# A change to a kernel

A Trainium2 kernel in raw Bass. Each change is traced through the code before it is run; then its result is given, and at the end why.

## The inputs

From the reference program:

~~~python
D_MODEL = 1024
BATCH = 1
SEQ = 256
DEPTH = 2
N_MEM = 256
RMS_EPS = 1e-6
N_SUBNORMS = 6
ML_HEADS = 4
ML_QK_DIM = D_MODEL // 2 // ML_HEADS
ML_V_DIM = D_MODEL // ML_HEADS
ML_CHUNK = 64
ML_GATE_CAP = 15.0
ML_IN_WIDTH = 2 * ML_HEADS * ML_QK_DIM + 2 * D_MODEL + 2 * ML_HEADS
SB_HEADS = 16
SB_HEAD_DIM = D_MODEL // SB_HEADS
SB_BLOCK = 128
XA_HEADS = 4
XA_HEAD_DIM = D_MODEL // XA_HEADS
D_FF = -(-8 * D_MODEL // (3 * 256)) * 256
N_ML_LAYERS = (DEPTH + 1) // 2
N_SB_LAYERS = DEPTH // 2
DEPTH_2 = 1
CHUNK = 64
Q_BLOCK = 128
EPS = 1e-6
HG_HEADS = 4
HG_DK = 128
HG_DV = 128
HG_WIDTH = HG_HEADS * HG_DK
FOX_HEADS = 8
FOX_DH = 64
FOX_WIDTH = FOX_HEADS * FOX_DH
MEM_HEADS = 4
MEM_DH = 128
MEM_WIDTH = MEM_HEADS * MEM_DH
N_BRANCH = 3
D_FF_2 = 2816
CONV_W = 3
IN_SPLITS = (HG_WIDTH, HG_WIDTH, HG_WIDTH, HG_WIDTH,
             FOX_WIDTH, FOX_WIDTH, FOX_WIDTH, FOX_HEADS,
             MEM_WIDTH, N_BRANCH * D_MODEL)
_drawn_inputs = setup_inputs
def setup_inputs(seed=0):
    out = dict(first_inputs(seed))
    for name, value in second_inputs(seed + 1).items():
        if name != "x":
            out[name + "_2"] = value
    return out
def setup_inputs(seed=0):
    import zlib
    import numpy as np
    out = dict(_drawn_inputs(seed))
    spreads = {}
    factors = {'ml_head_gain': 2.983,
     'mem_2': 2.677,
     'norm_mix_g_2': 8.0,
     'norm_mem_g_2': 8.0,
     'hgrn_lb_logits_2': 8.0,
     'hgrn_norm_g_2': 8.0,
     'fox_f_bias_2': 8.0,
     'fox_q_norm_g_2': 8.0,
     'fox_k_norm_g_2': 8.0,
     'mem_q_norm_g_2': 8.0,
     'mem_k_norm_g_2': 8.0,
     'norm_ffn_g_2': 8.0,
     'ffn_conv_b_2': 27.442}
    for name, (base, spread) in spreads.items():
        noise = np.random.default_rng([zlib.crc32(name.encode()), seed]).standard_normal(out[name].shape)
        drawn = base * np.exp(spread * noise) if base else spread * noise
        out[name] = __import__('jax').numpy.asarray(drawn.astype(out[name].dtype))
    for name, factor in factors.items():
        out[name] = (out[name] * factor).astype(out[name].dtype)
    return out
~~~

## The kernel

This version passes the check below. Parts that the changes do not touch are left out, as marked.

~~~python
from contextlib import ExitStack
import concourse.bass as bass
from concourse import mybir
ALU = mybir.AluOpType
ACT = mybir.ActivationFunctionType
AX = mybir.AxisListType
F32 = mybir.dt.float32
BF16 = mybir.dt.bfloat16
F32R = mybir.dt.float32r
U8 = mybir.dt.uint8
EPS = 1e-6
BIG = -1.0e30
D = 1024
NT = 2
FF = 2816
FT = FF // 128
NJ = FT // 2
NRAW = 3
NSP = 4
NAMES = """
K_act K_dve V_act V_dve act_step constants dve_step f_act f_cols f_conv f_first f_gate f_hi f_lo f_prod
f_tap2 f_up fb_in fx_e fx_m fx_p fx_pa fx_pd fx_s fx_t fx_v g1_in g2_in g3_in gains gains_T gate gb_in h_A
h_A01m h_cp h_d h_e h_f h_m1 h_m2 h_n h_o h_q h_r h_sq h_z half_sq heads_T hi_pool heads_a heads_d heads_n hg_act
hn_r hn_sq hn_ss ho_r ho_sq ho_ss lg_zero lo_first m2_act m2_dve mT_T mT_hi mT_lo m_T m_hi m_lo m_r m_sq m_x
# ... lines 25 to 31 stand in the diff
        "constants": (("mhalf", 1), ("ident", 1), ("identb", 1), ("sel", 2), ("masks", 3), ("ones", 2), ("levels", 1), ("v_ones",
        1), ("am0", 1)),
        "ml_act": (("mlq1", 1), ("ml_ig", 1), ("ml_fg", 1), ("ml_lf", 1), ("mlk1", 1), ("ml_em", 1), ("lb_exp", 1)),
# ... lines 35 to 47 left out
        self.n, self.of, self.raw, self.hi, self.lo = n, of, raw, hi, lo
# ... lines 49 to 51 left out
        self.both = both
class Chunk:
    def __init__(self, n, src, view, pieces, tm_no, cut):
        self.n, self.src, self.view, self.pieces, self.tm_no, self.cut = n, src, view, pieces, tm_no, cut
        self.end = pieces[-1].n + 1
# ... lines 57 to 64 left out
def build_program(nc, I, out):
    ctx = ExitStack()
    with ctx:
        def sb(name, shape, dt=F32):
            return ctx.enter_context(nc.sbuf_tensor(name, shape, dt))
        ps = ctx.enter_context(nc.psum_tensor("ps", [128, 8, 512], F32))
        raw = sb("raw", [128, NRAW, 2048])
        whi = sb("whi", [128, NSP, 1024], F32R)
        wlo = sb("wlo", [128, NSP, 1024], F32R)
        xr = sb("xr", [128, NT, D])
        xn = sb("xn", [128, NT, D])
# ... lines 76 to 88 left out
        mhalf = sb("mhalf", [128, 8])
# ... lines 90 to 98 left out
        def stat(n):
            o = taken[0]
            taken[0] += n
            return st[:, o:o + n]
# ... lines 103 to 125 left out
        C = {}
        order = []
        pieces = []
# ... lines 129 to 220 left out
        for name, c in (("hi", 1024), ("hg", 1536), ("fq", 2048), ("fk", 2560)):
# ... lines 222 to 229 left out
            tm_block(name, I[nm][0], c)
        out_block("mo", I["w_out_2"][0])
# ... lines 232 to 238 stand in the diff
        before = {}
        for name, steps in SHARED.items():
# ... lines 241 to 243 left out
                n += times
        def at(name, n):
# ... lines 246 to 251 stand in the diff
        hn_st = [stats(n) for n in (8, 8, 4, 4)]
        xa_st = [[(stat(2), stat(2), stat(2), stat(2)) for _ in range(4)] for _ in range(3)]
        fx_st = [(stat(8), stat(8), stat(8)) for _ in range(2)]
        junk, acol, emc, fcc, gq8 = stat(8), stat(16), stat(16), stat(16), stat(1)
        den_st = [(stat(4), stat(4), stat(4)) for _ in range(NT)]
        lb_mx, lb_e, lb_sum, lb, oml = stat(4), stat(8), stat(4), stat(4), stat(4)
# ... lines 258 to 265 left out
        xq = [reg(512 * i, 512).rearrange("p (k t) -> p k t", k=2) for i in range(3)]
# ... lines 267 to 285 left out
        hi = reg(6656, 1024).rearrange("p (t d) -> p t d", t=2)
# ... lines 287 to 302 left out
        def sig(i, t):
            return grow[:, i, 512 * t:512 * t + 512] if i < 4 else xn[:, t, 512 * (i - 4):512 * (i - 4) + 512]
# ... lines 305 to 307 left out
            return x.rearrange("p (b h l) -> p b h l", h=2, l=L)[:, :, 0, :]
        def half_bank(k, banks):
# ... lines 310 to 315 stand in the diff
                for i in range(2):
                    fm_piece(name, X, bank, i)
            def fm_piece(name, X, bank, i):
                p = C[name].pieces[i]
# ... lines 320 to 322 left out
                else:
                    pe.wait_ge(S["w_lo"], p.n + 1)
                for k in range(8):
# ... lines 326 to 328 left out
                    pe.matmul(o, p.hi[:, k, :], X.h[:, k, :], start=k == 0, stop=False)
# ... lines 330 to 332 left out
            def wide(p, X, bank):
                pe.wait_ge(S["w_lo"], p.n + 1)
                for k in range(8):
# ... lines 336 to 338 left out
                    for part in ("hi", "lo") if k == 0 else ("lo", "hi"):
                        if part == "hi":
                            m = pe.matmul(two(ps[:, bank, :]), p.hi[:, k, :], XT2[:, k, :, :], start=k == 0, stop=k == 7)
                        else:
                            pe.matmul(ps[:, bank, 0:256], p.lo[:, k, :], X.h[:, k, :], start=False, stop=False)
                m.then_inc(S["w_used"], 1)
            def first_hi(n, t, ks, after):
                r = slice(128 * t, 128 * t + 128)
                for k in ks:
                    if after:
                        pe.wait_ge(S["n_lo"], 56 + 8 * t + k + 1)
                    for i in n:
# ... lines 351 to 357 stand in the diff
            def first_lo(i):
                p = first[i]
                pe.wait_ge(S["w_lo"], p.n + 1)
                for k in range(8):
                    m = pe.matmul(ps[:, i, 0:256], p.lo[:, k, :], XTh[:, k, :], start=False, stop=k == 7)
                m.then_inc(S["w_used"], 1)
            def tm(name, X, k0, K, banks, second=None):
                for t in range(NT):
                    if t and second:
                        pe.wait_ge(*at(*second))
                    tm_tile(name, X, k0, K, banks[t], t)
            def tm_tile(name, X, k0, K, bank, t):
# ... lines 370 to 373 left out
                if not t:
                    m.then_inc(S["tm_first"], 1)
            def tm_piece(name, X, k0, K, bank, t, i):
                o, p = ps[:, bank, :], C[name].pieces[i]
                r = slice(128 * t, 128 * t + 128)
                if not t:
                    pe.wait_ge(S["w_lo"], p.n + 1)
# ... lines 381 to 389 left out
            def gate_rows(name, X, bank):
                p, = C[name].pieces
                o = ps[:, bank, 0:256]
                pe.wait_ge(S["w_lo"], p.n + 1)
# ... lines 394 to 443 left out
            def cross_attention(l, X, between):
# ... lines 445 to 452 left out
                def head_scores(h):
# ... lines 454 to 456 left out
                    else:
                        pe.wait_ge(S["xe"], 4 * l + h - 1)
                    pe.wait_ge(S["xq"], 4 * l + h + 1)
# ... lines 460 to 479 left out
                fm_piece(f"xq{l}_3", X, 3, 1)
# ... lines 481 to 489 left out
                head_part(1, 1, 1)
                out_chunk(f"xo{l}_", 2, O)
# ... lines 492 to 513 stand in the diff
                        p = pp[i]
                        if not t:
                            pe.wait_ge(S["w_lo"], p.n + 1)
# ... lines 517 to 525 stand in the diff
                            m.then_inc(S["f_first"], 1)
                for j in range(NJ):
                    if f == 2 and j == 0:
                        continue
                    if j >= (2 if f == 2 else 1):
                        pe.wait_ge(S["f_gate"], NJ * f + j)
                    for i, p in enumerate(C[f"g{f}_{j}"].pieces):
                        wide(p, X, 4 + i)
                    if j >= (2 if f == 2 else 1):
                        pe.wait_ge(S["f_up"], NJ * f + j)
                    elif f == 0:
                        pe.wait_ge(S["K_dve"], 4)
                    elif f == 1:
# ... lines 539 to 570 left out
            for h in (1, 2, 3, 0):
# ... lines 572 to 580 left out
                pe.matmul(ps[:, b, 256:384], sel, lg[:, 128:256], start=False, stop=True,
                          skip_group_check=True).then_inc(S["ml_log"], 1)
# ... lines 583 to 673 left out
            def sb_values(p):
# ... lines 675 to 681 left out
                for h in range(2):
                    o = ps[64 * h:64 * h + 64, 3 if p < 6 else 4, :]
                    d = 128 * p + 64 * h
                    pe.matmul(o[:, c:c + 256], Vs[:, 0, d:d + 64], Aw[p % 2][:, h, 0:256], start=True, stop=False,
                              skip_group_check=True)
# ... lines 687 to 885 left out
            def fox_values(g):
                pe.wait_ge(S["fx_pa"], 2 * g + 2)
                pe.wait_ge(S["fx_pd"], 2 * g + 2)
                for h4 in range(4):
                    h, c = 4 * g + h4, 256 * (h4 // 2)
                    o = ps[64 * (h % 2):64 * (h % 2) + 64, 4, :]
                    pe.matmul(o[:, c:c + 256], fv[:, 0, 64 * h:64 * h + 64], PTf[:, h4, 0:256], start=True, stop=False,
                              skip_group_check=True)
# ... lines 894 to 1009 left out
        def scalar_program(act):
            made = [0]
            own = [0]
            def hi_to(n):
# ... lines 1014 to 1029 stand in the diff
                own[0] += 1
                i.then_inc(S["act_step"], 1)
                return own[0]
            def squares(no, tiles=range(NT)):
                for t in tiles:
                    if no == 0:
                        act.wait_ge(S[f"x_in{t}"], 16)
                    else:
                        act.wait_ge(S["resid"], 2 * no - 1 + t)
                    act.activation(xn[:, t, :], xr[:, t, :], ACT.Square, accum_out=n_st[no][t][0]).then_inc(S["n_sq"], 1)
            def mem_squares(i):
                for t in range(NT):
                    act.wait_ge(S[f"mem{i}_in{t}"], 16)
                    act.activation(mem_n[i][:, t, :], mem_tm[:, t, :], ACT.Square, accum_out=m_st[i][t][0]).then_inc(S["m_sq"], 1)
            def norm_hi(no, g):
                for k in range(8):
# ... lines 1046 to 1049 left out
                    act.activation(XTh[:, k, :], ps[:, b, 256 * half:256 * half + 256], ACT.Copy,
                                   scale=g[:, k:k + 1]).then_inc(S["n_hi"], 1)
            def mem_hi(i, part, g):
                for k in range(4):
# ... lines 1054 to 1057 left out
                    act.activation(memTh[:, 4 * part + k, :], ps[:, b, 256 * half:256 * half + 256], ACT.Copy,
                                   scale=g[:, 4 * part + k:4 * part + k + 1]).then_inc(S["m_hi"], 1)
            def post_squares(i, first, second):
                for t in range(NT):
                    sem, v = (first, second)[t]
                    act.wait_ge(*at(sem, v))
                    act.activation(heads(xn[:, t, :], 2), ps[:, 2 * t:2 * t + 2, :], ACT.Square,
                                   accum_out=pa_st[i][t][0]).then_inc(S["pa_sq"], 1)
            def evac(dst, name, bank, sem, t=1):
                act.wait_ge(*((S["w_used"], end(name)) if t else (S["tm_first"], C[name].tm_no)))
                act.activation(dst, ps[:, bank, :], ACT.Copy).then_inc(S[sem], 1)
            def through(dst, f, name, banks, sem):
                for t in range(NT):
                    act.wait_ge(*((S["w_used"], end(name)) if t else (S["tm_first"], C[name].tm_no)))
# ... lines 1072 to 1115 left out
            def feed_forward(f):
                def hidden(j):
# ... lines 1118 to 1123 left out
                    for i in range(2):
                        k = 2 * j + i
                        c = act.activation(two(tmp)[:, i, :], two(f_sum[j % 2])[:, i, :], ACT.Identity,
                                           scale=taps(2, k), bias=taps(3, k))
# ... lines 1128 to 1132 left out
                for j in range(NJ):
# ... lines 1134 to 1138 left out
                    act.wait_ge(S["f_prod"], NJ * f + j + 1)
                    if j >= 3:
                        act.wait_ge(S["w_used"], end(f"d{f}_{j - 3}"))
                    act.activation(Hr[j % 3][:, 0:2, :].rearrange("p a t -> p (a t)"), f_prod[j % 2],
                                   ACT.Copy).then_inc(S["f_hi"], 1)
                    if j >= 2:
                        past(f"d{f}_{j - 2}")
                past(f"d{f}_{NJ - 2}")
            act.dma_start(grows[0:96, 0, :], I["norm_gains"].rearrange("l i (k p) -> (l i k) p", p=128)).then_inc(S["g1_in"], 16)
            act.dma_start(gb[0:4, 0:1], I["ml_b_gate"][:, 0:4].rearrange("o p -> p o")).then_inc(S["gb_in"], 16)
# ... lines 1149 to 1155 stand in the diff
            hi_to(4)
            past("mlq0")
            past("mlq1")
            act.wait_ge(S["w_used"], end("mlq1"))
            act.activation(q3[:, 2:4, :], two(ps[:, 1, :]), ACT.Copy).then_inc(S["mlq1"], 1)
            past("mlg")
            hi_to(end("mlk0") - 1 + NSP)
            act.wait_ge(*at("ml_u", 2))
            act.activation(ig, ig, ACT.Tanh, scale=1.0 / 15.0).then_inc(S["ml_ig"], 1)
            act.activation(fg, fg, ACT.Tanh, scale=1.0 / 15.0).then_inc(S["ml_fg"], 1)
            act.wait_ge(*at("ml_fg", 1))
            grown = step(act.activation(fg, fg, ACT.Exp, scale=-15.0))
# ... lines 1168 to 1172 left out
            act.activation(k3[:, 2:4, :], two(ps[:, 0, :]), ACT.Copy).then_inc(S["mlk1"], 1)
# ... lines 1174 to 1181 left out
            act.wait_ge(S["tm_first"], C["mlv0b"].tm_no)
            act.activation(V4[:, 0, 0:2, 0:256], two(ps[:, 1, :]), ACT.Copy).then_inc(S["mlv_act"], 1)
# ... lines 1184 to 1187 left out
            act.wait_ge(S["tm_first"], C["mlv1b"].tm_no)
            act.activation(V4[:, 0, 2:4, 0:256], two(ps[:, 3, :]), ACT.Copy).then_inc(S["mlv_act"], 1)
# ... lines 1190 to 1198 left out
            for t in range(NT):
                act.wait_ge(S["ml_hs"], t + 1)
                for h in range(4):
                    if t or h:
                        act.wait_ge(S["h_sq"], 4 * t + h)
                    act.activation(sq[:, 0:256], heads(xn[:, t, :], 4)[:, h, :], ACT.Square,
                                   accum_out=h_st[t][0][:, h:h + 1]).then_inc(S["h_sq"], 1)
# ... lines 1206 to 1213 left out
            for k in range(8):
# ... lines 1215 to 1218 left out
                act.activation(XTh[:, k, :], ps[:, b, 256 * half:256 * half + 256], ACT.Copy,
                               scale=g[:, k:k + 1]).then_inc(S["z_hi"], 1)
# ... lines 1221 to 1253 left out
            def sb_q(c):
                past(f"sbq{c}")
                act.wait_ge(S["w_used"], end(f"sbq{c}"))
                act.activation(qT[:, 2 * c:2 * c + 2, :], two(ps[:, (0, 2, 0, 2)[c], :]), ACT.Copy,
                               scale=0.125).then_inc(S["sb_q"], 1)
# ... lines 1259 to 1267 left out
            def sb_out(n):
                act.wait_ge(S["sb_v"], 2 * n + 2)
                act.activation(Oh2[n], two(ps[:, 3 if n < 3 else 4, :]), ACT.Copy).then_inc(S["sb_hi"], 1)
# ... lines 1271 to 1302 left out
            hi_to(end("K1_3") - 1 + NSP)
# ... lines 1304 to 1306 left out
            act.activation(Kx[:, 6:8, :], two(ps[:, 1, :]), ACT.Copy).then_inc(S["K_act"], 1)
            sb_out(2)
            sb_logs(7)
# ... lines 1310 to 1316 stand in the diff
            past("sbo3")
            squares(4)
# ... lines 1319 to 1324 left out
            post_squares(4, ("tm_first", C["xo1_3"].tm_no), ("w_used", end("xo1_3")))
            past("xo1_3")
            squares(5)
# ... lines 1328 to 1349 left out
            def decayed(i):
                kq = KQ[i % 2]
                act.wait_ge(S["h_d"], i + 1)
                act.activation(early(kq, 1 << i), early(kq, 1 << i), ACT.Exp, scale=-1.0).then_inc(S["h_e"], 1)
                act.activation(late(kq, 1 << i), late(kq, 1 << i), ACT.Exp).then_inc(S["h_e"], 1)
            def head_squares(n, sems):
                src, nh = hn_src[n]
                for t in range(NT):
                    act.wait_ge(*at(sems[t], 1))
                    act.activation(sqa[n][:, 512 * t:512 * t + 512], src[:, t, :], ACT.Square).then_inc(S["hn_sq"], 1)
            def turned(dst, bank, half, sem, need, done, **scale):
                act.wait_ge(*at(sem, need))
                act.activation(dst, ps[:, bank, 256 * half:256 * half + 256], ACT.Copy, **scale).then_inc(S[done], 1)
# ... lines 1363 to 1366 left out
            evac(hi[:, 1, :], "hib", 1, "hi_act")
# ... lines 1368 to 1375 left out
            past("fqb")
            evac(fq[:, 1, :], "fqb", 1, "fq_act")
# ... lines 1378 to 1387 stand in the diff
            act.activation(A01.rearrange("p h t -> p (h t)"), ps[:, 4, :], ACT.Copy).then_inc(S["h_A01"], 1)
            act.wait_ge(*at("f_min", 1))
            f_exp = step(act.activation(fc, fc, ACT.Exp))
            for t in range(NT):
                act.wait_ge(S["h_o"], t + 1)
                act.activation(KQ[0][:, 512 * t:512 * t + 512], ps[:, 6 + t, :], ACT.Square).then_inc(S["ho_sq"], 1)
# ... lines 1394 to 1420 left out
            def fox_exps(g):
                mx, sm, ri = fx_st[g]
                act.wait_ge(S["fx_m"], 2 * g + 2)
                for h4 in range(4):
                    for t in range(NT):
                        o = 4 * t + h4
                        e = act.activation(Pf[:, h4, cols[t]], ps[:, 4 + h4, cols[t]], ACT.Exp, bias=mx[:, o:o + 1],
                                           accum_out=sm[:, o:o + 1])
# ... lines 1429 to 1485 left out
            def half_square(t, half):
                c = slice(512 * half, 512 * half + 512)
                act.wait_ge(S["mo_add"], 2 * t + half + 1)
                act.activation(xn[:, t, c], xr[:, t, c], ACT.Square, scale=D ** -0.5,
                               accum_out=half_sq[t][half]).then_inc(S["half_sq"], 1)
            def tile_hi(t, g, tiles=range(8)):
                for k in tiles:
# ... lines 1493 to 1497 left out
                    act.activation(XTh[:, k, 128 * t:128 * t + 128], ps[:, b, o:o + 128], ACT.Copy,
                                   scale=g[:, k:k + 1]).then_inc(S["n_hi"], 1)
# ... lines 1500 to 1510 left out
        def vector_program(dve):
            made = [0]
            own = [0]
            def lo_to(n):
                while made[0] < min(n, len(pieces)):
                    p = pieces[made[0]]
                    if p.n == 2:
                        dve.wait_ge(S["lo_first"], 1)
                    if p.n != 1:
                        dve.wait_ge(S["w_hi"], p.n + 1)
                        dve.tensor_tensor(p.lo, p.raw, p.hi.bitcast(F32), ALU.subtract).then_inc(S["w_lo"], 2 if p.n == 2 else 1)
                    made[0] += 1
            def past(name):
                lo_to(end(name) + NSP)
            def step(i):
                own[0] += 1
                i.then_inc(S["dve_step"], 1)
                return own[0]
# ... lines 1529 to 1575 left out
                dve.wait_ge(S["dve_step"], step(dve.tensor_reduce(nm, two(ps[:, 4 + h % 2, :]), AX.X, ALU.max, negate=True)))
                dve.tensor_scalar(ns, nm, scale, None, ALU.mult).then_inc(S["xm"], 1)
                dve.wait_ge(S["xe"], 4 * l + h + 1)
                dve.wait_ge(S["dve_step"], step(dve.reciprocal(ri, sm)))
                dve.tensor_tensor(P, P, ri.unsqueeze(2).to_broadcast([128, 2, 256]), ALU.mult).then_inc(S["xp"], 1)
# ... lines 1581 to 1585 left out
            def cross_attention(l, between):
# ... lines 1587 to 1591 left out
                def head_out(h):
                    dve.wait_ge(S["xo_hi"], 4 * l + h + 1)
                    dve.tensor_tensor(Ol2[h], two(ps[:, 7, :]), Oh2[h].bitcast(F32), ALU.subtract).then_inc(S["xo"], 1)
# ... lines 1595 to 1615 left out
            def feed_forward(f):
                for j in range(NJ):
                    e = NJ * f + j + 1
                    bg, bu = up_banks(f, j)
                    if f == 2 and j == 0:
                        lo_to(end(f"g{f}_{j}") - 1 + NSP)
                    dve.wait_ge(S["w_used"], end(f"g{f}_{j}"))
                    dve.tensor_reduce(two(f_sum[j % 2]), ps[:, bg:bg + 2, :].rearrange("p b (a t) -> p b t a", a=2), AX.X, ALU.add).then_inc(S["f_gate"], 1)
                    past(f"g{f}_{j}")
                    if f == 2:
                        a4, tmp = two(f_sum[j % 2]), two(f_tmp[j % 2])
                        dve.wait_ge(S["f_tap2"], j + 1)
                        for i in range(2):
                            k = 2 * j + i
                            dve.wait_ge(S["dve_step"], step(dve.scalar_tensor_tensor(
                                tmp[:, i, 1:256], a4[:, i, 0:255], taps(1, k), tmp[:, i, 1:256], ALU.mult, ALU.add)))
# ... lines 1632 to 1637 stand in the diff
                    dve.wait_ge(S["f_act"], e)
                    dve.wait_ge(S["f_up"], e)
                    dve.tensor_tensor(f_prod[j % 2], f_prod[j % 2], f_tmp[j % 2], ALU.mult).then_inc(S["f_prod"], 1)
                    dve.wait_ge(S["f_hi"], e)
                    dve.tensor_tensor(Hr[j % 3][:, 2:4, :].rearrange("p a t -> p (a t)"), f_prod[j % 2],
                                      Hr[j % 3][:, 0:2, :].rearrange("p a t -> p (a t)").bitcast(F32),
                                      ALU.subtract).then_inc(S["f_lo"], 1)
# ... lines 1645 to 1650 stand in the diff
            norm_lo(0, gain1(0, 0))
            lo_to(4)
# ... lines 1653 to 1658 left out
            for g, dst in ((32, fg), (0, ig)):
                dve.wait_ge(S["dve_step"], step(dve.tensor_scalar(dst, ps[g:g + 4, 2, 0:256], gb[g:g + 4, 0:1], None, ALU.add)))
                dve.tensor_tensor(dst, ps[64 + g:68 + g, 2, 0:256], dst, ALU.add).then_inc(S["ml_u"], 1)
# ... lines 1662 to 1665 left out
            dve.wait_ge(S["dve_step"], step(dve.tensor_tensor_scan(spc, onesf[0:4, :], fg, 0.0, ALU.mult, ALU.add)))
            dve.scalar_tensor_tensor(av, ig, 15.0, spc, ALU.mult, ALU.add).then_inc(S["ml_a"], 1)
            dve.wait_ge(*at("ml_a", 1))
            dve.wait_ge(S["dve_step"], step(dve.tensor_tensor_scan(mv_, av, av, 0.0, ALU.max, ALU.max)))
            dve.tensor_tensor(dv, spc, mv_, ALU.subtract).then_inc(S["ml_d"], 1)
            dve.wait_ge(*at("sel", 2))
            dve.wait_ge(S["dve_step"], step(dve.tensor_scalar(lg[0:4, :], mv_, -1.0, None, ALU.mult)))
# ... lines 1673 to 1696 left out
            dve.wait_ge(S["dve_step"], step(dve.tensor_tensor(lb_mx, l0, l1, ALU.max)))
# ... lines 1698 to 1700 left out
            dve.wait_ge(S["dve_step"], step(dve.tensor_tensor(lb_sum, lb_e[:, 0:4], lb_e[:, 4:8], ALU.add)))
            dve.wait_ge(S["dve_step"], step(dve.reciprocal(lb_sum, lb_sum)))
            dve.wait_ge(S["dve_step"], step(dve.tensor_tensor(lb, lb_e[:, 0:4], lb_sum, ALU.mult)))
# ... lines 1704 to 1710 left out
                dve.wait_ge(S["dve_step"], step(dve.tensor_copy(dn, ps[:, 4:8, 256:257].rearrange("p h o -> p (h o)"))))
                dve.wait_ge(*at("ml_em", 1))
                dve.wait_ge(S["dve_step"], step(dve.scalar_tensor_tensor(dm, dn, -1.0, emc[:, 8 * t + 4:8 * t + 8],
                                                                         ALU.mult, ALU.max)))
                dve.wait_ge(S["dve_step"], step(dve.tensor_tensor(dn, dn, dm, ALU.max)))
# ... lines 1716 to 1770 left out
                dve.wait_ge(S["dve_step"], step(dve.scalar_tensor_tensor(s, ps[:, b:b + 2, 0:384], 0.0, s, ALU.max, ALU.add)))
# ... lines 1772 to 1815 left out
            sb_turned(6)
            sb_sums(7)
# ... lines 1818 to 1824 stand in the diff
            past("sbo3")
            normed(4)
# ... lines 1827 to 1849 left out
            dve.wait_ge(S["dve_step"], bounds)
# ... lines 1851 to 1853 left out
            dve.wait_ge(S["dve_step"], step(f))
            dve.tensor_scalar(hk, hf, -1.0, 1.0, ALU.mult, ALU.add).then_inc(S["h_k"], 1)
# ... lines 1856 to 1886 left out
            def head_sums(n):
                src, nh = hn_src[n]
                for t in range(NT):
                    dve.wait_ge(S["hn_sq"], 2 * n + t + 1)
                    dve.tensor_reduce(hn_st[n][t][0], heads(sqa[n][:, 512 * t:512 * t + 512], nh), AX.X,
                                      ALU.add).then_inc(S["hn_ss"], 1)
# ... lines 1893 to 1925 left out
            kept(6, 5)
            head_sums(0)
# ... lines 1928 to 1933 stand in the diff
            first_tile(fk[:, 0, :], "fkb", 2, "fk_dve")
            kept(7, 6)
# ... lines 1936 to 1938 left out
            dve.wait_ge(S["dve_step"], step(dve.tensor_scalar(fl, ps[0:8, 0, 0:256], gb[0:8, 2:3], None, ALU.add)))
            dve.tensor_tensor(fl, ps[32:40, 0, 0:256], fl, ALU.add).then_inc(S["f_u"], 1)
# ... lines 1941 to 1944 left out
            dve.tensor_reduce(ho_st[0][0], heads(KQ[0][:, 0:512], 4), AX.X, ALU.add).then_inc(S["ho_ss"], 1)
            dve.wait_ge(*at("f_ln", 1))
            dve.wait_ge(S["dve_step"], step(dve.scalar_tensor_tensor(fl, fl, 0.0, fc, ALU.min, ALU.subtract)))
            dve.tensor_tensor_scan(fc, onesf[0:8, :], fl, 0.0, ALU.mult, ALU.add).then_inc(S["f_c"], 1)
            dve.wait_ge(S["ho_sq"], 2)
            dve.tensor_reduce(ho_st[1][0], heads(KQ[0][:, 512:1024], 4), AX.X, ALU.add).then_inc(S["ho_ss"], 1)
# ... lines 1951 to 1970 left out
            dve.wait_ge(S["dve_step"], step(dve.tensor_scalar(lg[0:8, :], fc, -1.0, None, ALU.mult)))
# ... lines 1972 to 1991 left out
                    dve.wait_ge(S["dve_step"], step(dve.tensor_reduce(m, ps[:, 4:8, cols[t]], AX.X, ALU.max)))
                    dve.wait_ge(S["dve_step"], step(dve.tensor_tensor(m, m, fcol, ALU.add)))
# ... lines 1994 to 2066 left out
            def half_add(t, half):
                c, name = slice(512 * half, 512 * half + 512), ("mo2", "mo3")[half]
                dve.wait_ge(*((S["w_used"], end(name)) if t else (S["tm_first"], C[name].tm_no)))
                dve.tensor_tensor(xr[:, t, c], xr[:, t, c], ps[:, 2 * t + half, :], ALU.add).then_inc(S["mo_add"], 1)
            def tile_lo(t, g, tiles):
                for k in tiles:
                    b, half = half_bank(k, (4, 5, 6, 7))
                    n, o, r = 56 + 8 * t + k, 256 * half + 128 * t, slice(128 * t, 128 * t + 128)
# ... lines 2075 to 2084 left out
            normed(7, (1,))
            lo_to(end("mo2") - 1 + NSP)
# ... lines 2087 to 2097 stand in the diff
                own[0] += 1
                i.then_inc(S["pool_step"], 1)
                return own[0]
            def rstd(stat3, n, cnt, sem, need, done):
                ss, m, r = stat3
                pool.wait_ge(*at(sem, need))
                pool.wait_ge(S["pool_step"], step(pool.tensor_scalar(m, ss, 1.0 / cnt, EPS, ALU.mult, ALU.add)))
                pool.tensor_tensor(r, m, mhalf[:, 0:n], ALU.pow).then_inc(S[done], 1)
            def norm(no):
                for t in range(NT):
                    rstd(n_st[no][t], 1, D, "n_sq", 2 * no + t + 1, "n_r")
# ... lines 2109 to 2111 left out
            def post_norm(i):
                for t in range(NT):
                    rstd(pa_st[i][t], 1, D, "pa_sq", 2 * i + t + 1, "pa_r")
# ... lines 2115 to 2117 left out
            def head_norm(n):
                nh = hn_src[n][1]
                for t in range(NT):
                    rstd(hn_st[n][t], nh, 512 // nh, "hn_ss", 2 * n + t + 1, "hn_r")
            pool.memset(ident[:, :], 0.0)
            z = step(pool.memset(identb[:, :], 0.0))
            pool.memset(mhalf[:, :], -0.5).then_inc(S["mhalf"], 1)
            pool.wait_ge(S["pool_step"], z)
# ... lines 2126 to 2134 stand in the diff
            pool.memset(lg.bitcast(F32), 0.0).then_inc(S["sel"], 1)
            pool.tensor_tensor(selr[:, :], ident[:, 0:8], ident[:, 32:40], ALU.add).then_inc(S["sel"], 1)
            for m, cm, st_, base in ((mInc, -1, 1, 0), (mStr, -1, 1, -1), (mRow, 1, -1, 0)):
                pool.wait_ge(S["pool_step"], step(pool.memset(m[:, :], 0.0)))
# ... lines 2139 to 2142 left out
            pool.wait_ge(S["pool_step"], z)
# ... lines 2144 to 2146 left out
            pool.wait_ge(S["pool_step"], z)
            for i in range(7):
                L = 1 << i
                v = late(lf[:, i, :], L)
                pool.wait_ge(S["pool_step"], step(pool.memset(v, 1.0)))
                pool.wait_ge(S["pool_step"], step(pool.affine_select(
# ... lines 2153 to 2155 left out
            pool.wait_ge(S["pool_step"], z)
# ... lines 2157 to 2210 left out
            for t in range(NT):
                rstd(ho_st[t], 4, 128, "ho_ss", t + 1, "ho_r")
# ... lines 2213 to 2215 left out
            for n, half in enumerate((0, 0, 1, 1)):
                for t in range(NT):
# ... lines 2218 to 2220 left out
                    if n:
                        pool.wait_ge(S["mg"], 2 * n + t - 1)
# ... lines 2223 to 2229 stand in the diff
                ss, m, r = n_st[7][t]
                pool.wait_ge(S["half_sq"], 2 * t + 2)
                pool.wait_ge(S["pool_step"], step(pool.tensor_scalar(m, half_sq[t][0], half_sq[t][1], EPS, ALU.add, ALU.add)))
                pool.tensor_tensor(r, m, mhalf[:, 0:1], ALU.pow).then_inc(S["n_r"], 1)
        def sync_program(sp):
            for t in range(NT):
                sp.dma_start(xr[:, t, :], x2[:, t, :]).then_inc(S[f"x_in{t}"], 16)
            for c in order:
                if c.n >= NRAW:
                    sp.wait_ge(S["w_lo"], order[c.n - NRAW].end)
                src, sem = c.src.rearrange("(k p) c -> p k c", p=128), S[f"w_raw{c.n % NRAW}"]
                if c.n == 0:
                    sp.dma_start(c.pieces[0].raw, src[:, :, 0:128]).then_inc(S["w_first"], 16)
                    sp.dma_start(c.pieces[1].raw, src[:, :, 128:256]).then_inc(sem, 16)
                    continue
                sp.dma_start(c.view, src).then_inc(sem, 16)
# ... lines 2246 to 2257 stand in the diff
            sync_program(e)
        @block.scalar
# ... lines 2260 to 2289 left out
~~~

## The check

Each version is built for the chip and then run in the instruction-level simulator with its race detector on. The run must end, and the outputs must be finite and agree with the reference within bounds. A version can fail by a data race, a semaphore race, a deadlock, NaN or inf, wrong values, a read of memory that it has not written, or a refusal by the build. The simulator fills memory that was never written with NaN and refuses most reads of bytes that still belong to an earlier tile.

## Change 1, to the kernel above

~~~diff
--- before.py
+++ after.py
@@ -25,7 +25,7 @@
 mem0_in0 mem0_in1 mem1_in0 mem1_in1 mg mg0 ml_act ml_cols ml_dec ml_dve ml_hs ml_log ml_num ml_og ml_p ml_qk
 ml_z mlv_act mlv_dve mo_add mt n_T n_hi n_lo n_r n_sq n_x out pa_m pa_r pa_sq pool_step resid row_in0 row_in1
 row_in2 row_in3 row_in4 row_in5 sb_a sb_c sb_hi sb_k sb_ln sb_lo sb_q sb_t sb_v sb_w sb_z sbv_act sbv_dve
-tm_first w_first w_hi w_lo w_raw0 w_raw1 w_raw2 w_used x_in0 x_in1 xe xm xo xo_hi xp xq xs xt xv xw ya_hi
+tm_first w_first w_hi w_lo w_raw0 w_raw1 w_raw2 w_used x_in0 x_in1 xe xm xo xo_hi xp xq xs xt xv xw x_half ya_hi
 ya_lo yb_hi yb_lo z_T z_hi z_lo
 """
 SHARED = {
@@ -232,7 +232,7 @@
         ffn_block(2, I["ffn_w_up_2"][0], I["ffn_w_down_2"][0])
         def end(name):
             return C[name].end
-        pool_piece = C["u2_0"].pieces[0]
+        pool_pieces = [pieces[1], C["u2_0"].pieces[0]]
         S = {}
         for name in NAMES.split():
             S[name] = ctx.enter_context(nc.semaphore(name))
@@ -246,6 +246,7 @@
             return S[name], before.get(name, 0) + n
         n_st = [stats(1) for _ in range(8)]
         half_sq = [(stat(1), stat(1)) for _ in range(NT)]
+        x_sq = (n_st[0][1][0], stat(1))
         m_st = [stats(1) for _ in range(2)]
         pa_st = [stats(1) for _ in range(6)]
         h_st, ho_st = stats(4), stats(4)
@@ -310,6 +311,8 @@
             return banks[k // 4 * 2 + k % 2], k % 4 // 2
         def up_banks(f, j):
             return (0, 2) if f == 2 and j == 0 else (4, 6)
+        def last_groups(t):
+            return [(0, 0, 512), (1, 0, 256), (1, 256, 512)] if t else [(0, 0, 512), (1, 0, 512)]
         head_hi, head_lo = ([x[i // 2][:, i % 2, :] for i in range(8)] for x in (Oh2, Ol2))
         def tensor_program(pe):
             def fm(name, X, bank):
@@ -351,7 +354,7 @@
                         p = first[i]
                         if not t and k == 0:
                             if i == 2:
-                                pe.wait_ge(S["hi_pool"], 1)
+                                pe.wait_ge(S["hi_pool"], 2)
                             else:
                                 pe.wait_ge(S["w_hi"], p.n + 1)
                         pe.matmul(two(ps[:, i, :])[:, :, r], p.hi[:, k, :], XT2[:, k, :, r], start=not t and k == 0, stop=False)
@@ -492,22 +495,21 @@
                 out_chunk(f"xo{l}_", 3, O)
             def feed_forward(f, X):
                 def down(j):
-                    e = NJ * f + j + 1
                     last = j == NJ - 1
-                    pe.wait_ge(S["f_lo"], e)
+                    pe.wait_ge(S["f_lo"], NJ * f + j + 1)
                     h = Hr[j % 3]
                     pp = C[f"d{f}_{j}"].pieces
                     if last and f == 2:
                         for t in range(NT):
                             r = slice(128 * t, 128 * t + 128)
-                            for half in range(2):
-                                o, c = ps[:, 2 * t + half, :], slice(512 * half, 512 * half + 512)
+                            for half, a, e in last_groups(t):
+                                o, c = ps[:, 2 * t + half, a:e], slice(512 * half + a, 512 * half + e)
                                 for i, p in enumerate(pp):
                                     if not t and not half:
                                         pe.wait_ge(S["w_lo"], p.n + 1)
-                                    pe.matmul(o, h[:, i, r], p.hi[:, 0, c], start=False, stop=False)
-                                    pe.matmul(o, h[:, i, r], p.lo[:, 0, c], start=False, stop=False)
-                                    m = pe.matmul(o, h[:, 2 + i, r], p.hi[:, 0, c], start=False, stop=i == 1)
+                                    pe.matmul(o, h[:, i, r], p.hi[:, 0, c], start=False, stop=False, skip_group_check=t == half == 1)
+                                    pe.matmul(o, h[:, i, r], p.lo[:, 0, c], start=False, stop=False, skip_group_check=True)
+                                    m = pe.matmul(o, h[:, 2 + i, r], p.hi[:, 0, c], start=False, stop=i == 1, skip_group_check=t == half == 1)
                                 m.then_inc(S["f_first"], 1)
                         return
                     for i, t in ([(0, 0), (1, 0), (0, 1), (1, 1)] if last else [(0, 0), (0, 1), (1, 0), (1, 1)]):
@@ -517,9 +519,10 @@
                         r = slice(128 * t, 128 * t + 128)
                         for half in range(2):
                             o, c = ps[:, 2 * t + half, :], slice(512 * half, 512 * half + 512)
-                            pe.matmul(o, h[:, i, r], p.hi[:, 0, c], start=j == 0 and i == 0, stop=False)
-                            pe.matmul(o, h[:, i, r], p.lo[:, 0, c], start=False, stop=False)
-                            m = pe.matmul(o, h[:, 2 + i, r], p.hi[:, 0, c], start=False, stop=last and i == 1)
+                            skip = f == 2 and t == half == 1
+                            pe.matmul(o, h[:, i, r], p.hi[:, 0, c], start=j == 0 and i == 0, stop=False, skip_group_check=skip)
+                            pe.matmul(o, h[:, i, r], p.lo[:, 0, c], start=False, stop=False, skip_group_check=skip)
+                            m = pe.matmul(o, h[:, 2 + i, r], p.hi[:, 0, c], start=False, stop=last and i == 1, skip_group_check=skip)
                         if t:
                             m.then_inc(S["w_used"], 1)
                         elif last and i == 1:
@@ -1014,16 +1017,17 @@
                 while made[0] < min(n, len(pieces)):
                     p = pieces[made[0]]
                     made[0] += 1
-                    if p is pool_piece:
-                        act.wait_ge(S["hi_pool"], 1)
+                    if p is pool_pieces[1]:
+                        act.wait_ge(S["hi_pool"], 2)
+                    if p in pool_pieces:
                         continue
                     if p.n == 0:
                         act.wait_ge(S["w_first"], 16)
-                    elif p.n == 1 or pieces[p.n - 1].of != p.of:
+                    elif pieces[p.n - 1].of != p.of:
                         act.wait_ge(S[f"w_raw{p.of % NRAW}"], 16 * (p.of // NRAW + 1))
                     if p.n >= NSP:
                         act.wait_ge(S["w_used"], p.n - NSP + 1)
-                    act.activation(p.hi, p.raw, ACT.Copy).then_inc(S["w_hi"], 2 if p.n == pool_piece.n + 1 else 1)
+                    act.activation(p.hi, p.raw, ACT.Copy).then_inc(S["w_hi"], 2 if pieces[p.n - 1] in pool_pieces else 1)
             def past(name):
                 hi_to(end(name) + NSP)
             def step(i):
@@ -1149,7 +1153,9 @@
             act.dma_start(gb[32:36, 0:1], I["ml_b_gate"][:, 4:8].rearrange("o p -> p o")).then_inc(S["gb_in"], 16)
             act.wait_ge(*at("mhalf", 1))
             step(act.activation(junk, mhalf[:, :], ACT.Square))
-            squares(0)
+            squares(0, (0,))
+            act.wait_ge(S["x_in1"], 16)
+            act.activation(xn[:, 1, 0:512], xr[:, 1, 0:512], ACT.Square, scale=D ** -0.5, accum_out=x_sq[0]).then_inc(S["n_sq"], 1)
             hi_to(2)
             act.wait_ge(S["gains"], 1)
             norm_hi(0, gain1(0, 0))
@@ -1310,7 +1316,6 @@
             past("sbo0")
             sb_exps(7)
             past("sbo1")
-            hi_to(end("sbo2") - 1 + NSP)
             sb_out(3)
             past("sbo2")
             post_squares(3, ("tm_first", C["sbo3"].tm_no), ("w_used", end("sbo3")))
@@ -1378,10 +1383,10 @@
             decayed(6)
             past("fka")
             head_squares(0, ("fq_dve", "fq_act"))
+            past("fkb")
             act.wait_ge(S["h_d"], 8)
             act.activation(kq7[:, :, 0, :], kq7[:, :, 0, :], ACT.Exp, scale=-1.0).then_inc(S["h_e"], 1)
             act.activation(kq7[:, :, 1, :], G4[:, :, 1, :], ACT.Exp).then_inc(S["h_e"], 1)
-            past("fkb")
             evac(fk[:, 1, :], "fkb", 3, "fk_act")
             past("ff")
             act.wait_ge(S["h_A01m"], 1)
@@ -1632,6 +1637,8 @@
                             c = dve.scalar_tensor_tensor(tmp[:, i, 2:256], a4[:, i, 0:254], taps(0, k), tmp[:, i, 2:256],
                                                          ALU.mult, ALU.add)
                         c.then_inc(S["f_conv"], 1)
+                    if f == 2 and j == 0:
+                        lo_to(end(f"u{f}_{j}") - 1 + NSP)
                     dve.wait_ge(S["w_used"], end(f"u{f}_{j}"))
                     dve.tensor_reduce(two(f_prod[j % 2]), ps[:, bu:bu + 2, :].rearrange("p b (a t) -> p b t a", a=2), AX.X, ALU.add).then_inc(S["f_up"], 1)
                     past(f"u{f}_{j}")
@@ -1645,6 +1652,10 @@
                     if j >= 2:
                         past(f"d{f}_{j - 2}")
                 past(f"d{f}_{NJ - 2}")
+            dve.wait_ge(S["x_in1"], 16)
+            dve.wait_ge(S["dve_step"], step(dve.scalar_tensor_tensor(xn[:, 1, 512:1024], xr[:, 1, 512:1024], 1.0 / D,
+                                                                     xr[:, 1, 512:1024], ALU.mult, ALU.mult)))
+            dve.tensor_reduce(x_sq[1], xn[:, 1, 512:1024], AX.X, ALU.add).then_inc(S["x_half"], 1)
             gain_columns(0)
             normed(0)
             lo_to(2)
@@ -1818,7 +1829,6 @@
             past("sbo0")
             sb_turned(7)
             past("sbo1")
-            lo_to(end("sbo2") - 1 + NSP)
             sb_rest(3)
             past("sbo2")
             post_add(3, end("sbo3") - 1 + NSP)
@@ -1928,6 +1938,7 @@
             dve.wait_ge(S["h_A"], 7)
             dve.tensor_tensor(kq7[:, :, 0, :], G4[:, :, 0, :], G4[:, :, 0, 127:128].to_broadcast([128, 4, 128]),
                               ALU.subtract).then_inc(S["h_d"], 1)
+            lo_to(end("fkb") - 1 + NSP)
             dve.wait_ge(S["h_e"], 15)
             dve.tensor_tensor(kq7[:, :, 0, :], kq7[:, :, 0, :], k4[:, :, 0, :], ALU.mult).then_inc(S["h_m1"], 1)
             past("fkb")
@@ -2087,11 +2098,12 @@
             tile_lo(1, gain2(32), range(8))
             past("mo3")
             feed_forward(2)
+            n = 2
             for t in range(NT):
-                for half in range(2):
-                    c = slice(512 * half, 512 * half + 512)
-                    dve.wait_ge(S["f_first"], 3 + 2 * t + half)
-                    dve.tensor_tensor(xr[:, t, c], xr[:, t, c], ps[:, 2 * t + half, :], ALU.add).then_inc(S["resid"], 1)
+                for half, a, e in last_groups(t):
+                    c, n = slice(512 * half + a, 512 * half + e), n + 1
+                    dve.wait_ge(S["f_first"], n)
+                    dve.tensor_tensor(xr[:, t, c], xr[:, t, c], ps[:, 2 * t + half, a:e], ALU.add).then_inc(S["resid"], 1)
         def gpsimd_program(pool):
             own = [0]
             def step(i):
@@ -2126,9 +2138,16 @@
             pool.affine_select(ident[:, :], ident[:, :], [[-1, 128]], ALU.not_equal, 1.0, base=0,
                                channel_multiplier=1).then_inc(S["ident"], 1)
             pool.wait_ge(*at("mhalf", 1))
-            norm(0)
-            second = pieces[1]
-            pool.wait_ge(S["w_hi"], 2)
+            rstd(n_st[0][0], 1, D, "n_sq", 1, "n_r")
+            ss, m, r = n_st[0][1]
+            pool.wait_ge(S["n_sq"], 2)
+            pool.wait_ge(S["x_half"], 1)
+            pool.wait_ge(S["pool_step"], step(pool.tensor_scalar(m, x_sq[0], x_sq[1], EPS, ALU.add, ALU.add)))
+            pool.tensor_tensor(r, m, mhalf[:, 0:1], ALU.pow).then_inc(S["n_r"], 1)
+            second = pool_pieces[0]
+            pool.wait_ge(S["w_raw0"], 16)
+            pool.tensor_copy(second.hi, second.raw).then_inc(S["hi_pool"], 1)
+            pool.wait_ge(S["hi_pool"], 1)
             pool.tensor_tensor(second.lo, second.raw, second.hi.bitcast(F32), ALU.subtract).then_inc(S["lo_first"], 1)
             pool.affine_select(identb[:, :], identb[:, :], [[-1, 128]], ALU.not_equal, 1.0, base=0,
                                channel_multiplier=1).then_inc(S["identb"], 1)
@@ -2223,7 +2242,7 @@
                     pool.tensor_tensor(dst, dst, bt[:, 512 * t:512 * t + 512], ALU.add).then_inc(S["mg"], 1)
             for t in range(NT):
                 if t:
-                    p = pool_piece
+                    p = pool_pieces[1]
                     pool.wait_ge(S[f"w_raw{p.of % NRAW}"], 16 * (p.of // NRAW + 1))
                     pool.wait_ge(S["w_used"], p.n - NSP + 1)
                     pool.tensor_copy(p.hi, p.raw).then_inc(S["hi_pool"], 1)
@@ -2246,12 +2265,13 @@
                 if c is C["mlg"]:
                     for t in range(NT):
                         sp.dma_start(mem_tm[:, t, :], m1[:, t, :]).then_inc(S[f"mem0_in{t}"], 16)
+            n = 12
             for t in range(NT):
-                for half in range(2):
-                    c = slice(512 * half, 512 * half + 512)
-                    sp.wait_ge(S["resid"], 13 + 2 * t + half)
+                for half, a, e in last_groups(t):
+                    c, n = slice(512 * half + a, 512 * half + e), n + 1
+                    sp.wait_ge(S["resid"], n)
                     sp.dma_start(o2[:, t, c], xr[:, t, c]).then_inc(S["out"], 16)
-            sp.wait_ge(S["out"], 64)
+            sp.wait_ge(S["out"], 80)
         block = ctx.enter_context(nc.Block())
         @block.sync
         def _(e):
~~~

### Trace

1. The hunks in order.
- NAMES gains `x_half`.
- `pool_pieces` = piece 1 and the first piece of `u2_0`.
- `x_sq` = (`n_st[0][1][0]`, one new stat column).
- `last_groups(t)`: tile 1 splits half 1 into columns 0:256 and 256:512.
- PE `first_hi` waits `hi_pool` 2 instead of 1.
- PE last `down` of f=2 loops over `last_groups`, five `f_first` increments, `skip_group_check`.
- PE ordinary `down`: `skip_group_check` on bank 3 for f=2.
- ACT `hi_to` skips both pool pieces; `w_raw` condition and `w_hi` increments change.
- ACT squares only `xr[:, 1, 0:512]` of tile 1.
- ACT drops `hi_to(end("sbo2") - 1 + NSP)`; `past("fkb")` moves before the `h_d` 8 wait.
- DVE adds `lo_to` before the `u2_0` wait, adds the square and sum of `xr[:, 1, 512:1024]`, drops `lo_to` at sbo2, adds `lo_to(end("fkb") - 1 + NSP)`.
- DVE final adds follow `last_groups` on banks 0 to 3.
- Pool: split rstd for tile 1, copies piece 1's hi.
- SP: five stores, `out` 80.

2. Piece 1 moved to Pool. ACT runs piece 0 (`w_hi` = 1), skips piece 1, and piece 2 adds 2 because `pieces[1] in pool_pieces`: `w_hi` = 3 = p.n + 1. For p.n = 0, `pieces[-1]` is the last piece, not a pool piece, so the increment is 1. Chunk 0 holds pieces 0 and 1 only, as the two DMAs show, so piece 2 starts a new chunk and waits its own `w_raw`. Pool waits `w_raw0` 16, copies, waits `hi_pool` 1, writes lo, raises `lo_first`. DVE at p.n = 2 waits `lo_first` 1 and `w_hi` 3 and adds 2 to `w_lo`, giving 3. PE's `fm_piece` prints `pe.wait_ge(S["w_lo"], p.n + 1)` only in its else branch; the branch above it, lines 320 to 322, is left out. A wait of `w_lo` 2 is met at 3, which lies behind `lo_first` and so behind the hi copy. The counts agree.

3. Legality of the Pool copy: `second.hi` is an F32R SBUF tile, and `pool.tensor_copy(p.hi, p.raw)` already writes the same tile type for the other pool piece; both operands are SBUF. `hi_pool` has one incrementing engine, values 1 then 2; PE and ACT wait 2 for the later piece. The second increment comes after Pool's own wait for 1, so the values are ordered.

4. First norm, tile 1. ACT writes `xn[:, 1, 0:512]` and `x_sq[0]` = sum(x²)/D via `scale=D ** -0.5`; `n_sq` reaches 2 as before. DVE writes `xn[:, 1, 512:1024]` = x/D·x, waits its step, reduces to `x_sq[1]`, raises `x_half`. The columns are disjoint. Pool waits `n_sq` 2 and `x_half` 1, adds both with EPS, and `n_r` reaches 2. `normed(0)` on DVE is left out; any rewrite of `xn` tile 1 gated on `n_r` 2 is behind both writers. The mean is the same. Size of `st` is left out; growth is one column.

5. Moved `hi_to`/`lo_to`. The dropped calls at sbo2 carried waits on `w_raw`, `w_used`, `w_hi`; `past("sbo2")` issues the same pieces later. Does `sb_out(3)` or `sb_rest(3)` now block PE? `sb_out(3)` waits `sb_v` 8, produced in attention; PE code between is left out. For `past("fkb")`: ACT needs `w_used` up to `end("fkb")` before `h_e` 15. The last of those pieces needs PE to finish fkb, whose lo pieces DVE made at `past("fqb")`, before `dve.wait_ge(S["h_e"], 15)`. The printed lines show no cycle; PE's waits ahead of fkb are left out. The added `lo_to` in f=2, j=0 only issues pieces earlier on the same pattern as the `g` call.

6. Counts at the tail. `f_first` is 2 after f=0 and f=1. Groups: (t0,h0) bank 0, value 3; (t0,h1) bank 1, value 4; (t1,h0) bank 2, value 5; (t1,h1,0:256) bank 3, value 6; (t1,h1,256:512) bank 3, value 7. DVE waits 3 to 7. `resid` goes 13 to 17, SP waits 13 to 17, five stores give 80. The shadowed `e` in `down` is no longer used for the wait. All match.

7. Accumulation. The last round has `start=False` everywhere; bank 3 was opened by `start=j == 0 and i == 0` over all 512 columns, so the bits are set and each sub-range accumulates. Values are the same if reads are clean. The group check on banks 0 to 2 has the middle matmul skipped and the others checked; its behaviour is left out.

8. Is bank 3 read while PE still writes it? After the sixth matmul of group (1,0,256), `m.then_inc(S["f_first"], 1)` makes 6. PE then issues six matmuls into `ps[:, 3, 256:512]` with no wait: the `w_lo` wait is under `not t and not half`. DVE does `dve.wait_ge(S["f_first"], n)` with n = 6 and reads `ps[:, 3, 0:256]`, all 128 partitions. That read is ordered after the first sub-group only. Nothing holds it until 7, and nothing holds PE until `resid` 16. The Trainium skill, "PSUM — Partial Sum Buffer", states that a TensorE write and a VectorE read in the same bank and quadrant collide even on disjoint columns, and that guards go by bank, not address. In the old code each add read a bank PE had finished while PE wrote the next bank. Here both accesses share bank 3, all four quadrants, unordered on every schedule. `skip_group_check` adds no semaphore.

9. Remaining tail: the store of `xr[:, 1, 512:768]` at `resid` 16 and the add into `xr[:, 1, 768:1024]` touch disjoint SBUF bytes, which needs no order.

10. Weighing. The semaphore counts close, and the moved pieces show no printed cycle, though a deadlock around fkb or a refusal over the group flags cannot be excluded from unseen lines. The certain fault in the printed lines is step 8: DVE's read of bank 3 columns 0:256 unordered with PE's writes to columns 256:512. The forecast is a PSUM bank conflict reported as a data race near the end of the run.

Verdict before the run: it fails with a data race (chance of passing: 22 in 100).

### Result

The version failed with a data race.

~~~text
PsumBankConflict: PSUM bank conflict (core 0): DVE READ(ps) and the earlier PE WRITE(ps) both use PSUM bank 3, partitions 0-31, and nothing orders them: the earlier instruction is PE instruction #7003 and engine DVE is only synchronized with PE instructions through #6997.
Prior Instruction I-12878 :  PE Matmult out=[dt.float32@ps_set+1792:[[4096, 128], [1, 256]]] in=[dt.float32r@whi_set+3840:[[4096, 128], [1, 256]], dt.float32r@RR_set+10112:[[11264, 128], [1, 128]]] start_tensor_calc=False stop_tensor_calc=True tile_size=(128, 128) tile_position=(0, 0)  update:S[f_first]++1
Current Instruction I-4582 : DVE TensorTensor wait:S[f_first]>=6 out=[dt.float32@xr_set+1536:[[2048, 128], [1, 256]]] in=[dt.float32@xr_set+1536:[[2048, 128], [1, 256]], dt.float32@ps_set+1536:[[4096, 128], [1, 256]]] op=AluOpType.add  update:S[resid]++1
~~~

## Trying a fix

Step 8 found this fault. DVE's add waits for `f_first` 6, which synchronizes it through PE #6997. PE #7003, the sixth and last matmul into `ps[:, 3, 256:512]`, raises `f_first` to 7. Both adds from bank 3 must wait for 7.

~~~diff
--- before.py
+++ after.py
@@ -2103,5 +2103,5 @@
                 for half, a, e in last_groups(t):
                     c, n = slice(512 * half + a, 512 * half + e), n + 1
-                    dve.wait_ge(S["f_first"], n)
+                    dve.wait_ge(S["f_first"], n if n < 6 else 7)
                     dve.tensor_tensor(xr[:, t, c], xr[:, t, c], ps[:, 2 * t + half, a:e], ALU.add).then_inc(S["resid"], 1)
         def gpsimd_program(pool):
~~~

The five adds wait for 3, 4, 5, 7 and 7, so PE's last matmul precedes both reads of bank 3. PE needs nothing from DVE after its last group starts, so waiting for 7 closes no cycle. The five `resid` increments and the 80 counted on `out` stay. The fault appeared near the end, where little is left to hide a second one; the disjoint output stores are the small remaining risk. Chance of passing: 94 in 100.

The patched version passed the check.

The patched version passed, so placing both reads of bank 3 after PE's last write there removes the fault; it was not run on a chip. The "must wait for 7" above is too strict for the add of columns 0:256: that read could also come before PE's first write of its last group, if PE waited for `resid` 16 there. The patch cures the fault with no more order than the bank needs. It gives up the overlap of the add for columns 0:256 with the six matmuls into 256:512. The column groups, the five adds and the five stores stay.

## Why change 1 failed

The deciding rule comes from the Trainium skill, "PSUM — Partial Sum Buffer": two engines in one bank and quadrant collide even on disjoint columns, so the guard goes by bank. Before the change each bank had one final group and one increment, and `3 + 2 * t + half` waited for it.

A chip would be harmed too (not run). Where the accesses overlap in time, that page reports `PSUM_COLLISION`, status 1004, and wrong read data.

The trace in hindsight. Step 8 decided it.

Steps 2, 4 and 5 rested on left-out lines: the first branch of `fm_piece`, `normed(0)`, and PE's waits ahead of fkb. Step 3 leaned on an existing Pool copy of the same type. Step 7 left the group check open.

The failing version built and ran to its tail, so the group flags were not refused. The patched version keeps those flags, the Pool piece, the split norm and the moved `past("fkb")`, so the deadlock doubt of steps 5 and 10 is closed for the simulator only.

To carry over. When a change splits a PSUM output into column ranges with a semaphore increment each so that another engine can read early, check whether the ranges share a bank and quadrant. If they do, each read must be ordered against every write into that bank and quadrant: the reader waits for the last write, or the writer waits for the read before it writes again. Disjoint columns do not separate the accesses.
